# A change to a kernel

A Trainium2 kernel in Tile. Each change is traced through the code before it is run; then its result is given, and at the end why.

## The inputs

From the reference program:

~~~python
D_MODEL = 1024
BATCH = 1
SEQ = 512
DEPTH = 1
SC_WIDTH = D_MODEL // 4
SC_GROUPS = 4
SC_KERNEL = 3
SB_HEAD_DIM = 64
SB_HEADS = (D_MODEL // 4) // SB_HEAD_DIM
SB_WIDTH = SB_HEADS * SB_HEAD_DIM
SB_BLOCK = 128
SSM_INNER = D_MODEL // 2
SSM_HEAD_DIM = 64
SSM_HEADS = SSM_INNER // SSM_HEAD_DIM
SSM_GROUPS = 2
SSM_STATE = 64
SSM_CONV = 4
SSM_CHUNK = 256
SSM_CONV_DIM = SSM_INNER + 2 * SSM_GROUPS * SSM_STATE
N_BRANCH = 3
FFN_HIDDEN = -(-8 * D_MODEL // (3 * 256)) * 256
NORM_EPS = 1e-6
N_MOD = 6
PROJ_SIZES = (SC_WIDTH, SC_WIDTH, SC_WIDTH,
              SB_WIDTH, SB_WIDTH, SB_WIDTH,
              SSM_INNER, SSM_CONV_DIM, SSM_HEADS,
              D_MODEL, D_MODEL, D_MODEL)
IN_PROJ = sum(PROJ_SIZES)
kernel_name = "hybrid_shortconv_stickbreak_ssd_block"
_drawn_inputs = setup_inputs
def setup_inputs(seed: int = 0) -> dict:
    key = jax.random.key(seed)
    ks = jax.random.split(key, 24)
    f32 = jnp.float32
    def nrm(k, shape, fan_in):
        return jax.random.normal(k, shape, f32) * (fan_in ** -0.5)
    def gain(k, shape):
        return 1.0 + 0.05 * jax.random.normal(k, shape, f32)
    dt0 = jnp.exp(jax.random.uniform(ks[14], (DEPTH, SSM_HEADS), f32,
                                     jnp.log(1e-3), jnp.log(1e-1)))
    return {
        "x": jax.random.normal(ks[0], (BATCH, SEQ, D_MODEL), f32),
        "c": jax.random.normal(ks[1], (BATCH, D_MODEL), f32),
        "mod_w": nrm(ks[2], (DEPTH, D_MODEL, N_MOD * D_MODEL), D_MODEL),
        "mod_b": 0.02 * jax.random.normal(ks[3], (DEPTH, N_MOD * D_MODEL), f32),
        "g_pre_mix": gain(ks[4], (DEPTH, D_MODEL)),
        "g_post_mix": gain(ks[5], (DEPTH, D_MODEL)),
        "g_pre_ffn": gain(ks[6], (DEPTH, D_MODEL)),
        "g_post_ffn": gain(ks[7], (DEPTH, D_MODEL)),
        "w_in": nrm(ks[8], (DEPTH, D_MODEL, IN_PROJ), D_MODEL),
        "sc_conv_w": nrm(ks[9], (DEPTH, SC_KERNEL, SC_WIDTH), SC_KERNEL),
        "ssm_conv_w": nrm(ks[10], (DEPTH, SSM_CONV, SSM_CONV_DIM), SSM_CONV),
        "ssm_conv_b": 0.02 * jax.random.normal(ks[11], (DEPTH, SSM_CONV_DIM), f32),
        "ssm_dt_bias": dt0 + jnp.log(-jnp.expm1(-dt0)),
        "ssm_a_log": jnp.log(jax.random.uniform(ks[12], (DEPTH, SSM_HEADS), f32, 1.0, 16.0)),
        "ssm_d": 1.0 + 0.1 * jax.random.normal(ks[13], (DEPTH, SSM_HEADS), f32),
        "ssm_norm_w": gain(ks[15], (DEPTH, SSM_INNER)),
        "w_sc_out": nrm(ks[16], (DEPTH, SC_WIDTH, D_MODEL), SC_WIDTH),
        "w_sb_out": nrm(ks[17], (DEPTH, SB_WIDTH, D_MODEL), SB_WIDTH),
        "w_ssm_out": nrm(ks[18], (DEPTH, SSM_INNER, D_MODEL), SSM_INNER),
        "w_o": nrm(ks[19], (DEPTH, D_MODEL, D_MODEL), D_MODEL),
        "w_ffn_in": nrm(ks[20], (DEPTH, D_MODEL, 2 * FFN_HIDDEN), D_MODEL),
        "w_ffn_out": nrm(ks[21], (DEPTH, FFN_HIDDEN, D_MODEL), FFN_HIDDEN),
    }
def setup_inputs(seed=0):
    import zlib
    import numpy as np
    out = dict(_drawn_inputs(seed))
    spreads = {}
    factors = {'ssm_conv_b': 8.0, 'ssm_d': 8.0, 'ssm_norm_w': 5.535}
    for name, (base, spread) in spreads.items():
        noise = np.random.default_rng([zlib.crc32(name.encode()), seed]).standard_normal(out[name].shape)
        drawn = base * np.exp(spread * noise) if base else spread * noise
        out[name] = __import__('jax').numpy.asarray(drawn.astype(out[name].dtype))
    for name, factor in factors.items():
        out[name] = (out[name] * factor).astype(out[name].dtype)
    return out
~~~

## The kernel

This version passes the check below. Parts that the changes do not touch are left out, as marked.

~~~python
from contextlib import ExitStack
import concourse.bass as bass
import concourse.tile as tile
from concourse import mybir
from concourse._compat import with_exitstack
F32 = mybir.dt.float32
FR = mybir.dt.float32r
AF = mybir.ActivationFunctionType
ALU = mybir.AluOpType
PSUM = bass.MemoryType.PSUM
P = 128
T = 512
NTB = T // P
D = 1024
KD = D // P
FFN = 2816
MF = FFN // P
EPS = 1e-6
NT2 = 39
LOOK = 3
LATE = 3
DBG = None
C_SCB, C_SCC, C_SCX = 0, 256, 512
C_Q, C_K, C_V = 768, 1024, 1280
C_Z, C_XBC, C_DT = 1536, 2048, 2816
C_GATE = (2824, 3848, 4872)
@with_exitstack
def hybrid_block(ctx: ExitStack, tc, x, c, mod_w, mod_b, g_pre_mix, g_post_mix, g_pre_ffn,
                 g_post_ffn, w_in, sc_conv_w, ssm_conv_w, ssm_conv_b, ssm_dt_bias, ssm_a_log,
                 ssm_d, ssm_norm_w, w_sc_out, w_sb_out, w_ssm_out, w_o, w_ffn_in, w_ffn_out,
                 out):
    nc = tc.nc
    vec, act, pool, pe = nc.vector, nc.scalar, nc.gpsimd, nc.tensor
    x, out = x[0], out[0]
    mod_w, mod_b, w_in = mod_w[0], mod_b[0], w_in[0]
    w_o, w_ffn_in, w_ffn_out = w_o[0], w_ffn_in[0], w_ffn_out[0]
    w_sc_out, w_sb_out, w_ssm_out = w_sc_out[0], w_sb_out[0], w_ssm_out[0]
    cp = ctx.enter_context(tc.tile_pool(name="cp", bufs=1))
    wp = ctx.enter_context(tc.tile_pool(name="wp", bufs=4))
    sm = ctx.enter_context(tc.tile_pool(name="sm", bufs=2))
    gp = ctx.enter_context(tc.tile_pool(name="gp", bufs=1))
    ps = ctx.enter_context(tc.tile_pool(name="ps", bufs=8, space=PSUM))
    def bank(name):
        return ps.tile([P, 512], F32, tag="bank", name=name)
    def dbg(name, ap):
        if DBG is not None:
            DBG(nc, name, ap)
    def half(hf):
        return slice(hf * 512, hf * 512 + 512)
    def blk(tb):
        return slice(tb * P, (tb + 1) * P)
    act.preload_act_table_set("natural_log_exp_and_others")
    hh = gp.tile([P, KD, T], FR, tag="h_hi", name="hh")
    hl = gp.tile([P, KD, T], FR, tag="h_lo", name="hl")
    ma = ExitStack()
    tp = ma.enter_context(tc.tile_pool(name="tp", bufs=1))
    def t2(name, dt=F32):
        return tp.tile([P, 512], dt, tag="t2", name=name, bufs=NT2)
    c8 = cp.tile([P, KD], F32, name="c8")
    nc.scalar.dma_start(c8, c[0].rearrange("(p r) -> p r", r=KD))
    def raw_tile():
        return wp.tile([P, 2048], F32, tag="wraw", name="wraw", bufs=3)
    def load_start(k):
        mwt = raw_tile().rearrange("p (r j n) -> p r j n", r=KD, j=2)
        for j in range(2):
            nc.sync.dma_start(
                mwt[:, :, j, :],
                mod_w[:, j * D + k * P:j * D + (k + 1) * P].rearrange("(p r) n -> p r n", r=KD))
        return mwt
    mws = {0: load_start(0)}
    xn = [[t2("xn") for _ in range(2)] for _ in range(NTB)]
    for tb in range(NTB):
        for hf in range(2):
            nc.sync.dma_start(xn[tb][hf], x[blk(tb), half(hf)])
    rows = cp.tile([P, P], F32, name="rows")
    R_GMIX, R_MODB, R_SC, R_SSM, R_CB, R_NW = 0, 8, 32, 38, 62, 68
    early = ((R_GMIX, g_pre_mix), (R_MODB, mod_b[0:2 * D].unsqueeze(0)))
    late = ((R_SC, sc_conv_w[0]), (R_SSM, ssm_conv_w[0]), (R_CB, ssm_conv_b),
            (R_NW, ssm_norm_w))
    def load_rows(eng, parts):
        for r0, src in parts:
            s2 = src.rearrange("a (r q) -> (a r) q", q=P)
            r0 = r0 + 32 if r0 >= 32 else r0
            eng.dma_start(rows[r0:r0 + s2.shape[0], :], s2)
    load_rows(nc.scalar, early)
    eps_c = cp.tile([P, 1], F32, name="eps_c")
    pool.memset(eps_c, EPS)
    one_c = cp.tile([P, 1], F32, name="one_c")
    pool.memset(one_c, 1.0)
    ident = cp.tile([P, P], F32, name="ident")
    pool.memset(ident, 0.0)
    pool.affine_select(out=ident, in_=ident, compare_op=ALU.not_equal, fill=1.0, base=0,
                       pattern=[[-1, P]], channel_multiplier=1)
    ones = cp.tile([P, P], F32, name="ones")
    pool.memset(ones, 1.0)
    onesr = cp.tile([P, P], FR, name="onesr")
    pool.memset(onesr.bitcast(F32), 1.0)
    load_rows(nc.gpsimd, late)
    dtb = cp.tile([P, 8], F32, name="dtb")
    nc.gpsimd.dma_start(dtb, ssm_dt_bias[0].partition_broadcast(P))
    aneg = cp.tile([P, 8], F32, name="aneg")
    nc.gpsimd.dma_start(aneg, ssm_a_log[0].partition_broadcast(P))
    dsk = cp.tile([P, 8], F32, name="dsk")
    nc.gpsimd.dma_start(dsk, ssm_d[0].partition_broadcast(P))
    sc8 = cp.tile([P, KD], F32, name="sc8")
    act.activation(sc8, c8, AF.Exp, scale=-1.0)
    vec.tensor_scalar(sc8, sc8, 1.0, None, op0=ALU.add)
    vec.reciprocal(sc8, sc8)
    vec.tensor_tensor(sc8, sc8, c8, ALU.mult)
    def rstd_from(dst, ssum, n):
        act.activation(dst, ssum, AF.Ln, scale=1.0 / n, bias=eps_c)
        act.activation(dst, dst, AF.Exp, scale=-0.5)
    def split(hi, lo, src):
        act.copy(hi, src)
        vec.tensor_tensor(lo, src, hi.bitcast(F32), ALU.subtract)
    def mm3(o, whi, wlo, xhi, xlo, start, stop):
        pe.matmul(o, whi, xhi, start=start, stop=False)
        pe.matmul(o, whi, xlo, start=False, stop=False)
        pe.matmul(o, wlo, xhi, start=False, stop=stop)
    def sigm(dst, src):
        act.activation(dst, src, AF.Exp, scale=-1.0)
        act.activation(dst, dst, AF.Ln, bias=one_c)
        act.activation(dst, dst, AF.Exp, scale=-1.0)
    chunks, pieces, raws = [], [], []
    at = {"dma": 0, "split": 0, "use": 0, "raw": 0}
    def w_cols(src, c0, n=256):
        chunks.append(("cols", [[(0, KD, src[:, c0:c0 + n])]], n, n // P))
    def w_rows(src, k0, nk, fs, ncol):
        chunks.append(("rows", [[(0, nk, src[k0 * P:(k0 + nk) * P, fs])]], ncol,
                       nk * ncol // 1024))
    def load_chunk():
# ... lines 132 to 141 left out
        if kind == "mod":
            raws.append(got[0])
        for j in range(npc):
            for raw in got:
                pieces.append((kind, raw, ncol, j))
    def split_piece():
        while at["split"] >= len(pieces):
            load_chunk()
        kind, raw, ncol, j = pieces[at["split"]]
        n = {"cols": P, "v": 264, "rows": ncol}[kind]
        nk = {"cols": KD, "v": 2, "rows": 1024 // n}[kind]
        hi = wp.tile([P, 1024], FR, tag="whi", name="whi")[:, 0:nk * n]
        lo = wp.tile([P, 1024], FR, tag="wlo", name="wlo")[:, 0:nk * n]
# ... lines 155 to 157 left out
        if kind == "cols":
            split(hi, lo, raw[:, :, blk(j)])
        else:
            split(hi[:, :, 0:ncol], lo[:, :, 0:ncol], raw[:, ks, :])
        if kind == "v":
            split(hi[:, :, 256:264], lo[:, :, 256:264], wdr[:, ks, :])
        pieces[at["split"]] = (hi, lo)
        at["split"] += 1
    def piece():
        i = at["use"]
        at["use"] += 1
        while at["split"] < min(i + LOOK, n_pieces):
            split_piece()
        return pieces[i]
    def mod_chunk():
        i = at["raw"]
        at["raw"] += 1
        while len(raws) <= i:
            load_chunk()
        return raws[i]
    def mod_acc(acc, mw):
        vec.tensor_scalar(acc, mw[:, 0], sc8[:, 0:1], None, op0=ALU.mult)
        for r in range(1, KD):
            vec.scalar_tensor_tensor(acc, mw[:, r], sc8[:, r:r + 1], acc, op0=ALU.mult,
                                     op1=ALU.add)
    pv = bank("pv")
    pe.transpose(pv[:, 0:24], rows[0:24, :], ident[0:24, 0:24])
    V = cp.tile([P, 72], F32, name="V")
    vec.tensor_copy(V[:, 0:24], pv[:, 0:24])
    b1p = cp.tile([P, KD], F32, name="b1p")
    vec.tensor_scalar(b1p, V[:, R_MODB + 8:R_MODB + 16], 1.0, None, op0=ALU.add)
    def start_mod(k):
        mwt = mws.pop(k)
        acc = t2("smacc").rearrange("p (a n) -> p a n", a=2)
        mw2 = mwt.rearrange("p r j n -> p r (j n)")
        for r in range(KD):
            if r < 2:
                vec.tensor_scalar(acc[:, r, :], mw2[:, r], sc8[:, r:r + 1], None, op0=ALU.mult)
            else:
                vec.scalar_tensor_tensor(acc[:, r % 2, :], mw2[:, r], sc8[:, r:r + 1],
                                         acc[:, r % 2, :], op0=ALU.mult, op1=ALU.add)
        out_ = sm.tile([P, 256], F32, tag="macc", name="macc")
        vec.tensor_tensor(out_, acc[:, 0, :], acc[:, 1, :], ALU.add)
        return out_
    accs = {0: start_mod(0)}
    ss = sm.tile([P, NTB, 2], F32, name="ss1", bufs=1)
    rs = sm.tile([P, NTB], F32, name="rs1", bufs=1)
    for tb in range(NTB):
        for hf in range(2):
            sq = t2("sqx")
            act.activation(sq, xn[tb][hf], AF.Square, accum_out=ss[:, tb, hf:hf + 1])
        vec.tensor_tensor(rs[:, tb:tb + 1], ss[:, tb, 0:1], ss[:, tb, 1:2], ALU.add)
        rstd_from(rs[:, tb:tb + 1], rs[:, tb:tb + 1], D)
        vec.tensor_scalar(xn[tb][0], xn[tb][0], rs[:, tb:tb + 1], None, op0=ALU.mult)
    NX = 5
    XM = (4, 5, 0, 1, 2)
    px = {m: bank(f"xbc{m}") for m in XM}
    def start_h(k):
        pm = bank("pm")
        for j in range(2):
            pe.matmul(pm[:, j:j + 1], accs[k][:, blk(j)], ones[:, 0:1], start=True, stop=True)
        col = sm.tile([P, 2], F32, tag="mcol", name="mcol")
        vec.tensor_scalar(col[:, 0:1], pm[:, 0:1], V[:, R_MODB + k:R_MODB + k + 1], None,
                          op0=ALU.add)
        vec.tensor_scalar(col[:, 1:2], pm[:, 1:2], b1p[:, k:k + 1],
                          V[:, R_GMIX + k:R_GMIX + k + 1], op0=ALU.add, op1=ALU.mult)
        pt = bank("pt")
        for tb in range(NTB):
            pe.transpose(pt[:, blk(tb)], xn[tb][k // 4][:, blk(k % 4)], ident)
        h32 = t2("h32")
        act.activation(hh[:, k, :], pt, AF.Identity, scale=col[:, 1:2], bias=col[:, 0:1])
        act.activation(h32, pt, AF.Identity, scale=col[:, 1:2], bias=col[:, 0:1])
        vec.tensor_tensor(hl[:, k, :], h32, hh[:, k, :].bitcast(F32), ALU.subtract)
    def start_w(k):
        wr = tp.tile([P, NX * P], F32, tag="wxr", name="wxr", bufs=2)
        nc.sync.dma_start(wr[:, 0:2 * P], w_in[blk(k), C_XBC + 512:C_XBC + 768])
        nc.sync.dma_start(wr[:, 2 * P:], w_in[blk(k), C_XBC:C_XBC + (NX - 2) * P])
        wh = wp.tile([P, NX * P], FR, tag="whi", name="wxh")
        wl = wp.tile([P, NX * P], FR, tag="wlo", name="wxl")
        act.copy(wh, wr)
        pool.tensor_tensor(wl, wr, wh.bitcast(F32), ALU.subtract)
        return wh, wl
    ws = {0: start_w(0)}
    start_h(0)
    for k in range(KD):
        if k + 1 < KD:
            mws[k + 1] = load_start(k + 1)
            ws[k + 1] = start_w(k + 1)
            accs[k + 1] = start_mod(k + 1)
            if k == 1:
                for tb in range(NTB):
                    vec.tensor_scalar(xn[tb][1], xn[tb][1], rs[:, tb:tb + 1], None, op0=ALU.mult)
        wh, wl = ws.pop(k)
        def mms(i):
            mm3(px[XM[i]], wh[:, blk(i)], wl[:, blk(i)], hh[:, k, :], hl[:, k, :], k == 0,
                k == KD - 1)
        for i in range(NX):
            mms(i)
            if i == 2 and k + 1 < KD:
                start_h(k + 1)
    dbg("hh", hh.bitcast(F32))
    pv = bank("pv2")
    pe.transpose(pv[:, 32:72], rows[64:104, :], ident[64:104, 64:104])
    vec.tensor_copy(V[:, 32:72], pv[:, 32:72])
    ut = tp.tile([P, P], F32, name="ut")
    pool.affine_select(out=ut, in_=ones, compare_op=ALU.is_ge, fill=0.0, base=0,
                       pattern=[[1, P]], channel_multiplier=-1)
    negones = tp.tile([P, P], FR, name="negones")
    pool.memset(negones.bitcast(F32), -1.0)
    tmpt = t2("tmpt")
    pool.affine_select(out=tmpt[:, 0:P], in_=negones.bitcast(F32), compare_op=ALU.is_ge, fill=0.0,
                       base=0, pattern=[[-1, P]], channel_multiplier=1)
    negtri = tp.tile([P, P], FR, name="negtri")
    vec.tensor_copy(negtri, tmpt[:, 0:P])
    sel = tp.tile([40, 8, P], FR, name="sel")
    for q in range(2):
        s_ = t2("sel32")
        s4 = s_[0:40].rearrange("p (h t) -> p h t", h=4)
        pool.memset(s4, 0.0)
        for b in (0, -32):
            pool.affine_select(out=s4, in_=s4, compare_op=ALU.not_equal, fill=1.0,
                               base=b - 4 * q, pattern=[[-1, 4], [0, P]], channel_multiplier=1)
        vec.tensor_copy(sel[:, 4 * q:4 * q + 4, :], s4)
    act.activation(aneg, aneg, AF.Exp)
    vec.tensor_scalar(aneg, aneg, -1.0, None, op0=ALU.mult)
    dcol = cp.tile([P, 4], F32, name="dcol")
    d2 = dsk.rearrange("p (m e) -> p m e", e=2)
    vec.tensor_copy(dcol[0:64, :], d2[0:64, :, 0])
    vec.tensor_copy(dcol[64:128, :], d2[64:128, :, 1])
    x16 = gp.tile([P, 8, T], F32, tag="x16", name="xs")
    xs = [x16[:, m, :] for m in range(6)]
    vt = [x16[:, 6 + m, :] for m in range(2)]
    def ssm_conv(m, src):
        xp = tp.tile([P, T + 3], F32, tag="xp", name="xp", bufs=2)
        pool.memset(xp[:, 0:3], 0.0)
        act.copy(xp[:, 3:], src)
        cv = t2("cv")
        def wcol(k):
            return V[:, R_SSM + 6 * k + m:R_SSM + 6 * k + m + 1]
        vec.tensor_scalar(cv, xp[:, 3:], wcol(3), V[:, R_CB + m:R_CB + m + 1], op0=ALU.mult,
                          op1=ALU.add)
        for k in (2, 1, 0):
            vec.scalar_tensor_tensor(cv, xp[:, k:k + T], wcol(k), cv, op0=ALU.mult, op1=ALU.add)
        sigm(xs[m], cv)
        pool.tensor_tensor(xs[m], cv, xs[m], ALU.mult)
        dbg(f"xs{m}", xs[m])
    for m in XM:
        ssm_conv(m, px[m])
    def cm_tile(pt, w):
        for k in range(KD):
            mm3(pt, w[0][:, k, :], w[1][:, k, :], hh[:, k, :], hl[:, k, :], k == 0, k == KD - 1)
    def w_mod(part, q4):
        n0 = part * D + q4 * 256
        chunks.append(("mod", [[(0, KD, mod_w[:, n0:n0 + 256])]], 256, 0))
    def w_proj(mp):
        cs = slice(mp * 256, (mp + 1) * 256)
        chunks.append(("cols", [[(0, 2, w_sc_out[:, cs]), (2, 2, w_sb_out[:, cs]),
                                 (4, 4, w_ssm_out[:, cs])]], 256, 2))
    mods = [(p_, q4) for p_ in (2, 3, 4) for q4 in range(4)]
    MODS_AT = (1, 1, 2)
    w_cols(w_in, C_XBC + 384, P)
    chunks.append(("v", [[(0, KD, w_in[:, C_V:C_V + 256])]], 256, 4))
    for c0 in (C_Q, C_K, C_SCC, C_SCX, C_SCB, C_Z, C_Z + 256):
        w_cols(w_in, c0)
    for b in range(3):
        w_cols(w_in, C_GATE[b])
    nm = 0
    for mp in range(4):
        for b in range(3):
            if mp < 3:
                for _ in range(MODS_AT[b]):
                    w_mod(*mods[nm])
                    nm += 1
                w_cols(w_in, C_GATE[b] + (mp + 1) * 256)
        w_proj(mp)
    for _ in range(2):
        for kp in range(4):
            w_rows(w_o, 2 * kp, 2, slice(0, D), D)
    for mp in range(MF // 2):
        chunks.append(("cols", [[(0, KD, w_ffn_in[:, o + mp * 256:o + (mp + 1) * 256])]
                                for o in (0, FFN)], 256, 2))
    for hf in range(2):
        for k0 in range(0, MF, 4):
            w_rows(w_ffn_out, k0, min(4, MF - k0), half(hf), 512)
            if hf == 0 and k0 // 4 < 4:
                w_mod(5, k0 // 4)
    n_pieces = sum(ch[3] * len(ch[1]) for ch in chunks)
    dt = cp.tile([P, NTB, 8], F32, name="dt")
    wdr = cp.tile([P, KD, 8], F32, name="wdr")
    nc.gpsimd.dma_start(wdr, w_in[:, C_DT:C_DT + 8].rearrange("(k p) n -> p k n", p=P))
    px3 = bank("xbc3")
    cm_tile(px3, piece())
    pvts = [bank("pvt") for _ in range(NTB)]
    for k in range(KD):
        if k % 2 == 0:
            vh, vl = piece()
        for tb in range(NTB):
            mm3(pvts[tb][:, 0:264], hh[:, k, blk(tb)], hl[:, k, blk(tb)], vh[:, k % 2, :],
                vl[:, k % 2, :], k == 0, k == KD - 1)
    ssm_conv(3, px3)
    for tb in range(NTB):
        vec.tensor_tensor(dt[:, tb, :], pvts[tb][:, 256:264], dtb, ALU.add)
        act.copy(vt[tb // 2][:, (tb % 2) * 256:(tb % 2) * 256 + 256], pvts[tb][:, 0:256])
    def vblk(tb, h):
        return vt[tb // 2][:, (tb % 2) * 256 + h * 64:(tb % 2) * 256 + h * 64 + 64]
    def small(name):
        return sm.tile([P, NTB, 8], F32, tag="dts", name=name, bufs=4)
# ... lines 365 to 367 left out
    r_ = small("r_")
    vec.tensor_scalar(r_, e_, 2.0, None, op0=ALU.add)
    vec.reciprocal(r_, r_)
    vec.tensor_tensor(r_, r_, e_, ALU.mult)
    r2 = small("r2")
    vec.tensor_tensor(r2, r_, r_, ALU.mult)
    pl = small("pl")
    vec.tensor_scalar(pl, r2, 1.0 / 17.0, None, op0=ALU.mult)
    for n in (15, 13, 11, 9, 7, 5, 3):
        vec.scalar_tensor_tensor(pl, pl, 1.0 / n, r2, op0=ALU.add, op1=ALU.mult)
    vec.scalar_tensor_tensor(pl, pl, 1.0, r_, op0=ALU.add, op1=ALU.mult)
    vec.tensor_scalar(dt, dt, 0.0, None, op0=ALU.max)
    vec.scalar_tensor_tensor(dt, pl, 2.0, dt, op0=ALU.mult, op1=ALU.add)
    dbg("dt", dt)
    av = cp.tile([P, NTB, 8], F32, name="av")
    vec.tensor_tensor(av, dt, aneg.unsqueeze(1).to_broadcast([P, NTB, 8]), ALU.mult)
    qT = [t2("qT") for _ in range(2)]
    kz = [t2("kz") for _ in range(4)]
    for h in range(4):
        o = 64 - (h % 2) * 64
        pool.memset(kz[h][o:o + 64, :], 0.0)
    for m in range(2):
        pq = bank("pq")
# ... lines 391 to 399 left out
    def causal(t_):
        t4 = t_.rearrange("p (h t) -> p h t", h=4)
        pool.affine_select(out=t4, in_=t4, compare_op=ALU.is_gt, fill=0.0, base=0,
                           pattern=[[0, 4], [1, P]], channel_multiplier=-1)
# ... lines 404 to 470 left out
    def v8(t):
        return t.rearrange("p (h d) -> p h d", h=8)
    ys, zs = [], []
    yc16 = gp.tile([P, 8, T], FR, tag="x16", name="yc")
    ych = [yc16[:, m, :] for m in range(4)]
    ycl = [yc16[:, 4 + m, :] for m in range(4)]
    def ssd():
# ... lines 478 to 481 left out
        acs = cp.tile([P, 5, 8], F32, name="acs")
        tot = sm.tile([P, NTB, 8], F32, name="tot", bufs=1)
        vec.tensor_copy(tot, pa[:, 32:64].rearrange("p (a n) -> p a n", a=4))
        vec.tensor_copy(acs[:, 0:4, :], pa[:, 0:32].rearrange("p (a n) -> p a n", a=4))
        for tb in (1, 3):
# ... lines 487 to 489 left out
        for tb in range(NTB):
# ... lines 491 to 500 left out
        for tb in range(2):
            pe.transpose(ptb[:, tb * P:(tb + 1) * P], xs[4][:, tb * P:(tb + 1) * P], ident)
        btok = tp.tile([P, 2, P], F32, name="btok", bufs=1)
        act.copy(btok, ptb[:, 0:256].rearrange("p (a n) -> p a n", a=2))
        pr = bank("pr")
        for tb in range(NTB):
# ... lines 507 to 511 left out
        wend = sm.tile([P, 2, 8], F32, name="wend")
# ... lines 513 to 516 left out
        for tb in range(2):
# ... lines 518 to 574 left out
        def apply(h, py, decs, ce):
# ... lines 576 to 583 left out
            pe.matmul(py[rsl, 256:512], prev[:, h, :], ce[:, 0:256], start=False, stop=True,
                      skip_group_check=True)
            if h % 2:
                m = h // 2
                y = t2("ys")
                vec.scalar_tensor_tensor(y, xs[m], dcol[:, m:m + 1], py, op0=ALU.mult,
                                         op1=ALU.add)
                ys.append(y)
                dbg(f"ys{m}", y)
        queue, py = [], None
        for h in range(8):
            queue.append((h, decays(h)))
            yield
            if len(queue) > 1:
                h0, d = queue.pop(0)
                if h0 % 2 == 0:
                    py = bank("py")
                apply(h0, py, *d)
        apply(7, py, *queue.pop(0)[1])
        yield
        while len(zs) < 4:
            yield
        for g in range(2):
            sqs = []
            for j in range(2):
                m = 2 * g + j
                vec.tensor_tensor(ys[m], ys[m], zs[m], ALU.mult)
                sq = t2("sqy")
                act.activation(sq, ys[m], AF.Square)
                sh, sl = t2("sqh", FR), t2("sql", FR)
                split(sh, sl, sq)
                sqs += [sh, sl]
            yield
            pg = bank("pg")
            for j in range(4):
                pe.matmul(pg, onesr, sqs[j], start=(j == 0), stop=(j == 3))
            rg = t2("rg")
            rstd_from(rg, pg, 256)
            for j in range(2):
                m = 2 * g + j
                vec.scalar_tensor_tensor(ys[m], ys[m], V[:, R_NW + m:R_NW + m + 1], rg,
                                         op0=ALU.mult, op1=ALU.mult)
                split(ych[m], ycl[m], ys[m])
                dbg(f"yc{m}", ys[m])
        yield
    sides = []
    def pump():
        for g in list(sides):
            if next(g, "end") == "end":
                sides.remove(g)
    sides += [attention(), ssd()]
    yah = [t2("yah", FR) for _ in range(2)]
    yal = [t2("yal", FR) for _ in range(2)]
    cvs = []
    for m in range(2):
        p1 = bank("pscc")
        cm_tile(p1, piece())
        cc = t2("cc")
        act.copy(cc, p1)
        cvs.append(cc)
        pump()
    for m in range(2):
        p2 = bank("pscx")
        cm_tile(p2, piece())
        up = tp.tile([P, T + 3], F32, tag="xp", name="up", bufs=2)
        pool.memset(up[:, 0:2], 0.0)
        vec.tensor_tensor(up[:, 2:T + 2], p2, cvs[m], ALU.mult)
        cv = cvs[m]
        def wcol(k):
            return V[:, R_SC + 2 * k + m:R_SC + 2 * k + m + 1]
        vec.tensor_scalar(cv, up[:, 2:T + 2], wcol(2), None, op0=ALU.mult)
        for k in (1, 0):
            vec.scalar_tensor_tensor(cv, up[:, k:k + T], wcol(k), cv, op0=ALU.mult, op1=ALU.add)
        pump()
    for m in range(2):
        p3 = bank("pscb")
        cm_tile(p3, piece())
        vec.tensor_tensor(cvs[m], p3, cvs[m], ALU.mult)
        split(yah[m], yal[m], cvs[m])
        dbg(f"ya{m}", cvs[m])
        pump()
    for m in range(4):
        pz = bank("pzz")
# ... lines 667 to 669 left out
        vec.tensor_tensor(sg, sg, pz, ALU.mult)
        zs.append(sg)
        pump()
    def gate():
        pgt = bank("pgt")
        cm_tile(pgt, piece())
        gt = t2("gate")
        sigm(gt, pgt)
        pump()
        return gt
    gts = [gate() for _ in range(6)]
    while sides:
        pump()
    G1, SH, SC = ([t2(n) for _ in range(2)] for n in ("G1", "SH", "SC"))
    rows_of = {2: (G1, g_post_mix, 0.0), 3: (SH, None, 0.0), 4: (SC, g_pre_ffn, 1.0)}
    def mod_step(part, q4):
        dsts, gain, plus = rows_of[part]
        n0 = part * D + q4 * 256
        if gain is not None and q4 % 2 == 0:
            nc.gpsimd.dma_start(dsts[q4 // 2],
                                gain[0, q4 * 256:q4 * 256 + 512].partition_broadcast(P))
        dst = dsts[q4 // 2][:, (q4 % 2) * 256:(q4 % 2) * 256 + 256]
        brow = sm.tile([1, 256], F32, tag="brow", name="brow", bufs=2)
        nc.gpsimd.dma_start(brow, mod_b[n0:n0 + 256].unsqueeze(0))
        acc = sm.tile([P, 256], F32, tag="macc", name="macc2")
        mod_acc(acc, mod_chunk())
        vec.tensor_tensor(acc[0:1, :], acc[0:1, :], brow, ALU.add)
        ah = sm.tile([P, 256], FR, tag="mah", name="mah", bufs=1)
        al = sm.tile([P, 256], FR, tag="mal", name="mal", bufs=1)
        split(ah, al, acc)
        yield
        pm = bank("pmr")
        pe.matmul(pm[:, 0:256], onesr, ah, start=True, stop=False)
        pe.matmul(pm[:, 0:256], onesr, al, start=False, stop=True)
        if gain is None:
            act.copy(dst, pm[:, 0:256])
        else:
            vec.scalar_tensor_tensor(dst, pm[:, 0:256], plus, dst, op0=ALU.add, op1=ALU.mult)
    def mods_in_turn(steps):
        for st_ in steps:
            yield from mod_step(*st_)
            yield
    mh, ml = [], []
    nm = 0
    for mp in range(4):
        nxt = []
        for b in range(3):
            if mp < 3:
                n = MODS_AT[b]
                sides.append(mods_in_turn(mods[nm:nm + n]))
                nm += n
                nxt += [gate(), gate()]
                while sides:
                    pump()
        for j in range(2):
            m = 2 * mp + j
            hi, lo = piece()
            acc = None
            for b, (k0, nk, bh, bl) in enumerate(((0, 2, yah, yal), (2, 2, ybh, ybl),
                                                  (4, 4, ych, ycl))):
                pb = bank("pbr")
                for k in range(nk):
                    mm3(pb, hi[:, k0 + k, :], lo[:, k0 + k, :], bh[k], bl[k], k == 0,
                        k == nk - 1)
                gt = gts[2 * b + j]
                vec.tensor_tensor(gt, gt, pb, ALU.mult)
                if b:
                    vec.tensor_tensor(gt, gt, acc, ALU.add)
                acc = gt
            mh.append(t2("mh", FR))
            ml.append(t2("ml", FR))
            split(mh[m], ml[m], acc)
            dbg(f"mg{m}", acc)
        gts = nxt
    h2h = gp.tile([P, KD, T], FR, tag="h_hi", name="h2h")
    h2l = gp.tile([P, KD, T], FR, tag="h_lo", name="h2l")
    x1 = gp.tile([P, NTB, D], F32, tag="x16", name="x1")
    for tb in range(NTB):
        nc.gpsimd.dma_start(x1[:, tb, :], x[blk(tb), :])
    def wo_mm(pos, tb, w, k):
        for hf in range(2):
            mm3(pos[hf], mh[k][:, blk(tb)], ml[k][:, blk(tb)], w[0][:, 0, half(hf)],
                w[1][:, 0, half(hf)], k == 0, k == KD - 1)
    def x1_chain(tb, pos):
        st = sm.tile([P, 6], F32, tag="st", name="st", bufs=4)
        for hf in range(2):
            sq = t2("sq2")
            act.activation(sq, pos[hf], AF.Square, accum_out=st[:, hf:hf + 1])
        vec.tensor_tensor(st[:, 0:1], st[:, 0:1], st[:, 1:2], ALU.add)
        rstd_from(st[:, 2:3], st[:, 0:1], D)
        xms = []
        for hf in range(2):
            t_ = t2("t2k")
            xv = x1[:, tb, half(hf)]
            vec.scalar_tensor_tensor(t_, pos[hf], st[:, 2:3], G1[hf], op0=ALU.mult,
                                     op1=ALU.mult)
            vec.tensor_tensor(xv, xv, t_, ALU.add)
            act.activation(t_, xv, AF.Square, accum_out=st[:, 3 + hf:4 + hf])
            xm = t2("xm")
            pool.tensor_tensor(xm, xv, SC[hf], ALU.mult)
            xms.append(xm)
        vec.tensor_tensor(st[:, 3:4], st[:, 3:4], st[:, 4:5], ALU.add)
        rstd_from(st[:, 5:6], st[:, 3:4], D)
        for hf in range(2):
            vec.scalar_tensor_tensor(xms[hf], xms[hf], st[:, 5:6], SH[hf], op0=ALU.mult,
                                     op1=ALU.add)
        return xms
    def h2_tiles(tb, xms):
        for q in range(2):
            pt = bank("pt2")
            for j in range(4):
                pe.transpose(pt[:, blk(j)], xms[q][:, blk(j)], ident)
            p3 = pt.rearrange("p (k t) -> p k t", k=4)
            dst = slice(4 * q, 4 * q + 4)
            act.copy(h2h[:, dst, blk(tb)], p3)
            vec.tensor_tensor(h2l[:, dst, blk(tb)], p3, h2h[:, dst, blk(tb)].bitcast(F32),
                              ALU.subtract)
    todo = []
    for tp2 in range(2):
        tbs = (2 * tp2, 2 * tp2 + 1)
        pos = {tb: [bank("pwo") for _ in range(2)] for tb in tbs}
        ws = {}
# ... lines 792 to 797 left out
        for k in range(KD - LATE, KD):
            ws[k] = piece()
        for tb in tbs:
            for k in range(KD - LATE, KD):
                wo_mm(pos[tb], tb, ws[k], k)
            todo.append((tb, x1_chain(tb, pos[tb])))
    def ffn_mm(pt, w, ts, first, last):
        for k in range(KD):
            mm3(pt[:, ts], w[0][:, k, :], w[1][:, k, :], h2h[:, k, ts], h2l[:, k, ts], k == 0,
                k == KD - 1)
# ... lines 808 to 810 left out
    for i in range(4):
        pf[i], fw[i] = bank("pf"), piece()
        ffn_mm(pf[i], fw[i], lo_t, True, False)
        if i == 1:
            h2_tiles(*todo.pop(0))
    h2_tiles(*todo.pop(0))
    dbg("x1", x1)
    ma.close()
    fp = ctx.enter_context(tc.tile_pool(name="fp", bufs=1))
    fq = ctx.enter_context(tc.tile_pool(name="fq", bufs=2))
    fh = fp.tile([P, MF, T], FR, name="fh")
    fl = fp.tile([P, MF, T], FR, name="fl")
    for i in range(4):
        ffn_mm(pf[i], fw[i], hi_t, False, True)
    for m in range(MF):
        if m < 2:
            pg, pu = pf[2 * m], pf[2 * m + 1]
        else:
            pg, pu = bank("pfg"), bank("pfu")
            for pt in (pg, pu):
                ffn_mm(pt, piece(), all_t, True, True)
        f = fq.tile([P, T], F32, tag="f", name="f")
        sigm(f, pg)
        vec.tensor_tensor(f, f, pg, ALU.mult)
        vec.tensor_tensor(f, f, pu, ALU.mult)
        split(fh[:, m, :], fl[:, m, :], f)
    so = sm.tile([P, NTB, 4], F32, name="so", bufs=1)
    y0 = gp.tile([P, NTB, 512], F32, tag="h_hi", name="y0")
    tt = gp.tile([P, 8, 512], F32, tag="h_lo", name="tt")
    G2 = [tt[:, 0, :], tt[:, 1, :]]
    rows_of[5] = (G2, g_post_ffn, 0.0)
    def fo_mm(o, tb, w, k0):
        for k in range(2):
            mm3(o, fh[:, k0 + k, blk(tb)], fl[:, k0 + k, blk(tb)], w[0][:, k, :], w[1][:, k, :],
                k0 + k == 0, k0 + k == MF - 1)
    NPF = MF // 2
    for hf in range(2):
        acc = [bank(f"pfo{tb}") for tb in range(NTB)]
        ws = {}
        for i in range(NPF - LATE):
            w = piece()
            for tb in range(NTB):
                fo_mm(acc[tb], tb, w, 2 * i)
            if hf == 0:
                if i == 0:
                    sides.append(mods_in_turn([(5, q4) for q4 in range(4)]))
                pump()
        for i in range(NPF - LATE, NPF):
            ws[i] = piece()
        for tb in range(NTB):
            for i in range(NPF - LATE, NPF):
                fo_mm(acc[tb], tb, ws[i], 2 * i)
            act.activation(tt[:, 2 + tb, :], acc[tb], AF.Square, accum_out=so[:, tb, hf:hf + 1])
            if hf == 0:
                vec.tensor_tensor(y0[:, tb, :], acc[tb], G2[0], ALU.mult)
                continue
            xa, xb = x1[:, tb, 0:512], x1[:, tb, 512:1024]
            y1 = tt[:, 6 + tb % 2, :]
            vec.tensor_tensor(y1, acc[tb], G2[1], ALU.mult)
            vec.tensor_tensor(so[:, tb, 2:3], so[:, tb, 0:1], so[:, tb, 1:2], ALU.add)
            rstd_from(so[:, tb, 3:4], so[:, tb, 2:3], D)
            vec.scalar_tensor_tensor(xa, y0[:, tb, :], so[:, tb, 3:4], xa, op0=ALU.mult,
                                     op1=ALU.add)
            nc.sync.dma_start(out[blk(tb), 0:512], xa)
            vec.scalar_tensor_tensor(xb, y1, so[:, tb, 3:4], xb, op0=ALU.mult, op1=ALU.add)
            nc.scalar.dma_start(out[blk(tb), 512:1024], xb)
_INS = ['x', 'c', 'mod_w', 'mod_b', 'g_pre_mix', 'g_post_mix', 'g_pre_ffn', 'g_post_ffn', 'w_in',
        'sc_conv_w', 'ssm_conv_w', 'ssm_conv_b', 'ssm_dt_bias', 'ssm_a_log', 'ssm_d',
        'ssm_norm_w', 'w_sc_out', 'w_sb_out', 'w_ssm_out', 'w_o', 'w_ffn_in', 'w_ffn_out']
_OUTS = [((1, 512, 1024), 'float32')]
def kernel(**inputs):
    import numpy as _np
    import concourse.bacc as _bacc
    from concourse.bass_utils import run_bass_kernel_spmd as _run
    nc = _bacc.Bacc("TRN2", target_bir_lowering=False, num_devices=1)
    arrays, args = {}, []
    for name in _INS:
        a = _np.ascontiguousarray(inputs[name])
        arrays[f"in_{name}_dram"] = a
        args.append(nc.dram_tensor(f"in_{name}_dram", a.shape, mybir.dt.from_np(a.dtype),
                                   kind="ExternalInput").ap())
    for i, (shape, dtype) in enumerate(_OUTS):
        args.append(nc.dram_tensor(f"out_{i}_dram", shape, mybir.dt.from_np(_np.dtype(dtype)),
# ... lines 894 to 896 left out
    r = _run(nc, [arrays], core_ids=[0])
    return r.results[0]["out_0_dram"]
~~~

## The check

Each version is built for the chip and then run in the instruction-level simulator with its race detector on. The run must end, and the outputs must be finite and agree with the reference within bounds. A version can fail by a data race, a semaphore race, a deadlock, NaN or inf, wrong values, a read of memory that it has not written, or a refusal by the build. The simulator fills memory that was never written with NaN and refuses most reads of bytes that still belong to an earlier tile. Tile gives a tile its slot at its first write; tiles of one tag take their slots in the order in which the code first writes them, while other ready work may be reordered; a deadlock over slots is found when the kernel is built.

## Change 1, to the kernel above

~~~diff
--- before.py
+++ after.py
@@ -68,8 +68,18 @@
                 mod_w[:, j * D + k * P:j * D + (k + 1) * P].rearrange("(p r) n -> p r n", r=KD))
         return mwt
     mws = {0: load_start(0)}
+    NX = 5
+    XM = (4, 5, 0, 1, 2)
+    def load_wx(k):
+        wr = tp.tile([P, NX * P], F32, tag="wxr", name="wxr", bufs=2)
+        nc.sync.dma_start(wr[:, 0:2 * P], w_in[blk(k), C_XBC + 512:C_XBC + 768])
+        nc.sync.dma_start(wr[:, 2 * P:], w_in[blk(k), C_XBC:C_XBC + (NX - 2) * P])
+        return wr
+    wrs = {}
     xn = [[t2("xn") for _ in range(2)] for _ in range(NTB)]
     for tb in range(NTB):
+        if tb == NTB - 1:
+            wrs[0] = load_wx(0)
         for hf in range(2):
             nc.sync.dma_start(xn[tb][hf], x[blk(tb), half(hf)])
     rows = cp.tile([P, P], F32, name="rows")
@@ -199,18 +209,30 @@
         out_ = sm.tile([P, 256], F32, tag="macc", name="macc")
         vec.tensor_tensor(out_, acc[:, 0, :], acc[:, 1, :], ALU.add)
         return out_
+    def start_w(k):
+        wr = wrs.pop(k)
+        wh = wp.tile([P, NX * P], FR, tag="whi", name="wxh")
+        wl = wp.tile([P, NX * P], FR, tag="wlo", name="wxl")
+        act.copy(wh, wr)
+        pool.tensor_tensor(wl, wr, wh.bitcast(F32), ALU.subtract)
+        return wh, wl
     accs = {0: start_mod(0)}
     ss = sm.tile([P, NTB, 2], F32, name="ss1", bufs=1)
     rs = sm.tile([P, NTB], F32, name="rs1", bufs=1)
+    ws = {}
     for tb in range(NTB):
+        if tb == NTB - 1:
+            ws[0] = start_w(0)
         for hf in range(2):
             sq = t2("sqx")
-            act.activation(sq, xn[tb][hf], AF.Square, accum_out=ss[:, tb, hf:hf + 1])
+            if hf == 0 or tb < NTB - 1:
+                act.activation(sq, xn[tb][hf], AF.Square, accum_out=ss[:, tb, hf:hf + 1])
+            else:
+                vec.scalar_tensor_tensor(sq, xn[tb][hf], 1.0, xn[tb][hf], op0=ALU.mult,
+                                         op1=ALU.mult, accum_out=ss[:, tb, hf:hf + 1])
         vec.tensor_tensor(rs[:, tb:tb + 1], ss[:, tb, 0:1], ss[:, tb, 1:2], ALU.add)
         rstd_from(rs[:, tb:tb + 1], rs[:, tb:tb + 1], D)
         vec.tensor_scalar(xn[tb][0], xn[tb][0], rs[:, tb:tb + 1], None, op0=ALU.mult)
-    NX = 5
-    XM = (4, 5, 0, 1, 2)
     px = {m: bank(f"xbc{m}") for m in XM}
     def start_h(k):
         pm = bank("pm")
@@ -228,33 +250,27 @@
         act.activation(hh[:, k, :], pt, AF.Identity, scale=col[:, 1:2], bias=col[:, 0:1])
         act.activation(h32, pt, AF.Identity, scale=col[:, 1:2], bias=col[:, 0:1])
         vec.tensor_tensor(hl[:, k, :], h32, hh[:, k, :].bitcast(F32), ALU.subtract)
-    def start_w(k):
-        wr = tp.tile([P, NX * P], F32, tag="wxr", name="wxr", bufs=2)
-        nc.sync.dma_start(wr[:, 0:2 * P], w_in[blk(k), C_XBC + 512:C_XBC + 768])
-        nc.sync.dma_start(wr[:, 2 * P:], w_in[blk(k), C_XBC:C_XBC + (NX - 2) * P])
-        wh = wp.tile([P, NX * P], FR, tag="whi", name="wxh")
-        wl = wp.tile([P, NX * P], FR, tag="wlo", name="wxl")
-        act.copy(wh, wr)
-        pool.tensor_tensor(wl, wr, wh.bitcast(F32), ALU.subtract)
-        return wh, wl
-    ws = {0: start_w(0)}
     start_h(0)
+    mws[1] = load_start(1)
+    accs[1] = start_mod(1)
     for k in range(KD):
         if k + 1 < KD:
-            mws[k + 1] = load_start(k + 1)
+            wrs[k + 1] = load_wx(k + 1)
             ws[k + 1] = start_w(k + 1)
-            accs[k + 1] = start_mod(k + 1)
-            if k == 1:
-                for tb in range(NTB):
-                    vec.tensor_scalar(xn[tb][1], xn[tb][1], rs[:, tb:tb + 1], None, op0=ALU.mult)
+        if k + 2 < KD:
+            mws[k + 2] = load_start(k + 2)
         wh, wl = ws.pop(k)
-        def mms(i):
+        for i in range(NX):
             mm3(px[XM[i]], wh[:, blk(i)], wl[:, blk(i)], hh[:, k, :], hl[:, k, :], k == 0,
                 k == KD - 1)
-        for i in range(NX):
-            mms(i)
-            if i == 2 and k + 1 < KD:
+            if i == 1 and k + 1 < KD:
+                if k == 2:
+                    for tb in range(NTB):
+                        vec.tensor_scalar(xn[tb][1], xn[tb][1], rs[:, tb:tb + 1], None,
+                                          op0=ALU.mult)
                 start_h(k + 1)
+                if k + 2 < KD:
+                    accs[k + 2] = start_mod(k + 2)
     dbg("hh", hh.bitcast(F32))
     pv = bank("pv2")
     pe.transpose(pv[:, 32:72], rows[64:104, :], ident[64:104, 64:104])
@@ -323,12 +339,12 @@
         w_cols(w_in, C_GATE[b])
     nm = 0
     for mp in range(4):
-        for b in range(3):
+        for j in range(3):
             if mp < 3:
-                for _ in range(MODS_AT[b]):
+                w_cols(w_in, C_GATE[j] + (mp + 1) * 256)
+                for _ in range((2, 1, 1)[j]):
                     w_mod(*mods[nm])
                     nm += 1
-                w_cols(w_in, C_GATE[b] + (mp + 1) * 256)
         w_proj(mp)
     for _ in range(2):
         for kp in range(4):
@@ -641,7 +657,7 @@
         cc = t2("cc")
         act.copy(cc, p1)
         cvs.append(cc)
-        pump()
+    pump()
     for m in range(2):
         p2 = bank("pscx")
         cm_tile(p2, piece())
@@ -682,45 +698,48 @@
         pump()
     G1, SH, SC = ([t2(n) for _ in range(2)] for n in ("G1", "SH", "SC"))
     rows_of = {2: (G1, g_post_mix, 0.0), 3: (SH, None, 0.0), 4: (SC, g_pre_ffn, 1.0)}
-    def mod_step(part, q4):
-        dsts, gain, plus = rows_of[part]
-        n0 = part * D + q4 * 256
-        if gain is not None and q4 % 2 == 0:
-            nc.gpsimd.dma_start(dsts[q4 // 2],
-                                gain[0, q4 * 256:q4 * 256 + 512].partition_broadcast(P))
-        dst = dsts[q4 // 2][:, (q4 % 2) * 256:(q4 % 2) * 256 + 256]
-        brow = sm.tile([1, 256], F32, tag="brow", name="brow", bufs=2)
-        nc.gpsimd.dma_start(brow, mod_b[n0:n0 + 256].unsqueeze(0))
-        acc = sm.tile([P, 256], F32, tag="macc", name="macc2")
-        mod_acc(acc, mod_chunk())
-        vec.tensor_tensor(acc[0:1, :], acc[0:1, :], brow, ALU.add)
-        ah = sm.tile([P, 256], FR, tag="mah", name="mah", bufs=1)
-        al = sm.tile([P, 256], FR, tag="mal", name="mal", bufs=1)
-        split(ah, al, acc)
+    def mods_in_turn(steps, rest):
+        def sums(part, q4):
+            dsts, gain, plus = rows_of[part]
+            n0 = part * D + q4 * 256
+            if gain is not None and q4 % 2 == 0:
+                nc.gpsimd.dma_start(dsts[q4 // 2],
+                                    gain[0, q4 * 256:q4 * 256 + 512].partition_broadcast(P))
+            brow = sm.tile([1, 256], F32, tag="brow", name="brow", bufs=2)
+            nc.gpsimd.dma_start(brow, mod_b[n0:n0 + 256].unsqueeze(0))
+            acc = sm.tile([P, 256], F32, tag="macc", name="macc2")
+            mod_acc(acc, mod_chunk())
+            vec.tensor_tensor(acc[0:1, :], acc[0:1, :], brow, ALU.add)
+            am = sm.tile([P, 2, 256], FR, tag="mah", name="mah", bufs=1)
+            split(am[:, 0, :], am[:, 1, :], acc)
+            return am
+        def row(part, q4, am):
+            dsts, gain, plus = rows_of[part]
+            dst = dsts[q4 // 2][:, (q4 % 2) * 256:(q4 % 2) * 256 + 256]
+            pm = bank("pmr")
+            pe.matmul(pm[:, 0:256], onesr, am[:, 0, :], start=True, stop=False)
+            pe.matmul(pm[:, 0:256], onesr, am[:, 1, :], start=False, stop=True)
+            if gain is None:
+                act.copy(dst, pm[:, 0:256])
+            else:
+                vec.scalar_tensor_tensor(dst, pm[:, 0:256], plus, dst, op0=ALU.add,
+                                         op1=ALU.mult)
+        last = None
+        for n, st_ in enumerate(steps):
+            if last is not None:
+                row(*last)
+            last = st_ + (sums(*st_),)
+            yield
+            if rest and n % 2:
+                yield
         yield
-        pm = bank("pmr")
-        pe.matmul(pm[:, 0:256], onesr, ah, start=True, stop=False)
-        pe.matmul(pm[:, 0:256], onesr, al, start=False, stop=True)
-        if gain is None:
-            act.copy(dst, pm[:, 0:256])
-        else:
-            vec.scalar_tensor_tensor(dst, pm[:, 0:256], plus, dst, op0=ALU.add, op1=ALU.mult)
-    def mods_in_turn(steps):
-        for st_ in steps:
-            yield from mod_step(*st_)
-            yield
+        row(*last)
     mh, ml = [], []
-    nm = 0
+    sides.append(mods_in_turn(mods, True))
     for mp in range(4):
         nxt = []
-        for b in range(3):
-            if mp < 3:
-                n = MODS_AT[b]
-                sides.append(mods_in_turn(mods[nm:nm + n]))
-                nm += n
-                nxt += [gate(), gate()]
-                while sides:
-                    pump()
+        if mp < 3:
+            nxt = [gate() for _ in range(6)]
         for j in range(2):
             m = 2 * mp + j
             hi, lo = piece()
@@ -853,7 +872,7 @@
                 fo_mm(acc[tb], tb, w, 2 * i)
             if hf == 0:
                 if i == 0:
-                    sides.append(mods_in_turn([(5, q4) for q4 in range(4)]))
+                    sides.append(mods_in_turn([(5, q4) for q4 in range(4)], False))
                 pump()
         for i in range(NPF - LATE, NPF):
             ws[i] = piece()
~~~

### Trace

1. Hunks in the diff's order.
 a. `NX`, `XM`, `load_wx` move up. `wrs[0]` is loaded before the last two `xn` DMAs. Tag `wxr`, bufs=2.
 b. `start_w` now takes `wrs.pop(k)`, and `ws[0]` is made at `tb == 3` (tags `whi`, `wlo`). The square of `xn[3][1]` moves to `vec.scalar_tensor_tensor` with `accum_out`.
 c. The k loop: `mws[1]` and `accs[1]` come before it; inside it `mws[k+2]`, `accs[k+2]`, and `start_h(k+1)` at `i == 1`. Tags `wraw`, `macc`, `t2` (the `smacc` tiles), `bank`.
 d. Chunk order: a gate chunk first, then 2, 1, 1 mod chunks.
 e. One `pump()` after the `pscc` loop instead of one per trip.
 f. `mod_step` becomes `sums` and `row` in one generator; `mah`+`mal` become one `[P, 2, 256]` tile `am`, tag `mah`, bufs=1.
 g. All 12 mods go in one side, `mods_in_turn(mods, True)`; the `while sides: pump()` after the gates is removed. The FFN mods pass `False`.

2. Hunk a/b. Is every name there in time? `load_wx` uses `tp`, `w_in`, `blk` and `C_XBC`, all defined above it. The two DMAs fill columns 0:256 and 256:640 of a 640-column tile, so `act.copy(wh, wr)` reads written bytes. `wxr` order is 0, 1, 2, ..., raw 0 is read by `start_w(0)` before `load_wx(1)`, and each later raw is read by `start_w(k+1)` right after `load_wx(k+1)`, so two slots suffice. Settled by `wr = wrs.pop(k)`.

3. The vector square. `xn[3][1]` is read twice as an SBUF input with 1.0 as an immediate; both inputs start in partition 0, so the different-quadrant hang in the Trainium skill's VectorE page cannot arise. The product is fp32, and the accumulator goes to `ss[:, 3, 1:2]`, read by the following `tensor_tensor`. The Trainium skill does not say which reduction this form's accumulator uses. A sum is the natural reading; some risk stays here.

4. The k loop. Before it: `accs[0]` is read by `start_h(0)`, then `accs[1]` is written. k=0: `mws[2]` loads; at i=1 `start_h(1)` reads `accs[1]`, then `accs[2]` is written. k=3: `start_h(4)` reads `xn[tb][1]`, scaled at k=2. k=6: no load, `start_h(7)` reads `accs[7]`, made at k=5. k=7: neither. At most two `macc` tiles are live in two slots, and `mws[k+2]` is consumed in the trip that loads it, within three `wraw` slots. Five `xbc` banks plus `pm` and `pt` make seven of eight. `start_h(k+1)` at i=1 writes `hh[:, k+1]`, not the `hh[:, k]` being read. Nothing wrong here.

5. Chunk order, trip mp=0. Gate pieces look 3 ahead. At the first gate, piece 3 forces mod0, mod1 and gate chunk 1 to be loaded: raws chunk0, mod0, mod1, then chunk1 in chunk0's slot after its second split, which is already written in the code. Gates 1 and 2 consume mod0 and mod1 in their pumps. Gate 3 loads mod2 and chunk2; gate 5 loads mod3 and the projection chunk, with mod2 consumed in gate 4's pump. No tile in the tag waits on a later one.

6. `am`, bufs=1. Within one generator `row(n)` is coded before `sums(n+1)`, so the only slot is read before it is rewritten. Space is the same, 2 x 256 fp32 against two tiles of 256.

7. Is the generator finished before its rows are used? Count yields with `rest` True.
 - pump 1: `sums(0)`, yield. pump 2: `row(0)`, `sums(1)`, yield. pump 3: the rest yield, since n=1 is odd.
 - pump 4: `row(1)`, `sums(2)`. pump 5: `row(2)`, `sums(3)`. pump 6: rest.
 Six pumps therefore do four steps, so 12 steps take 18 pumps; pump 17 does `row(10)`, `sums(11)` and pump 18 stops at the rest yield of n=11. After that come the bare `yield` and `row(*last)`: pump 19 reaches the yield and pump 20 would issue row 11.

8. How many pumps are there? `gate()` pumps once; `nxt = [gate() for _ in range(6)]` runs for mp 0, 1, 2: 18 pumps. At mp=3 there is none, and the draining `while sides: pump()` was removed. The printed lines of the projection loop, `x1_chain` and `h2_tiles` have no pump. Six lines are left out in the `w_o` loop (792 to 797) and three near `ffn_mm`; they are unchanged, and in the old code `sides` was empty there, so nothing printed gives them a reason to pump. The next printed pump is in the FFN-out loop.

9. Consequence for values. Step 11 is `(4, 3)`, whose `dst` is `SC[1][:, 256:512]`. The gain DMA at q4=2 wrote all 512 columns of `SC[1]`, so those bytes are written: they hold `g_pre_ffn` only. `pool.tensor_tensor(xm, xv, SC[hf], ALU.mult)` in `x1_chain` thus takes the gain without `(1 + scale)` for 256 channels. Taken alone, that is wrong values by a large factor, not an unwritten read.

10. Where does `row(*last)` land? In the FFN-out loop at i=0 the new side is appended and `pump()` takes the old one to pump 19. At i=1, pump 20 issues `row(4, 3, am)`: two matmuls into a new `pmr` bank, then `vec.scalar_tensor_tensor(dst, pm[:, 0:256], plus, dst, ...)`, which reads and writes `SC[1]`. `SC[1]` is a `t2` tile of pool `tp`, and `ma.close()` has run before `fp` opened and `fh`, `fl` took space.

11. Can that order be scheduled? A tile's release depends on all its accessors, so `SC[1]` stays unreleased until this late row is done. `fh` and `fl` (2 x 22 x 512 x 4 = 90112 bytes a partition) are placed after `tp` is closed, and their first write must await the release of the `t2` tiles beneath.
 The row needs a `pmr` bank. Tiles of tag `bank` are first written in code order, and the four `pfo` banks come before `pmr`. Their first matmul is `fo_mm(acc[tb], tb, w, 0)`, which reads `fh[:, 0]`. So `fh` waits for `SC[1]`, `SC[1]` for the row, the row for `pmr` after `pfo`, and `pfo` for `fh`. That closes a cycle, provided `fh` or `fl` lies over `tp`'s bytes or the pool's release waits as a whole.

12. The old `am` as well: at i=0 the new side's `sums(5, 0)` asks for the single `mah` slot while the old `am` is still to be read by the row at i=1. That write waits for the same row, so it hangs on the cycle too; without the cycle it would only be late.

13. Hunk e: dropping one pump in the `pscc` loop delays the sides, but the later pumps and `while sides: pump()` before `G1` still drain them. The attention body is partly left out; no fault follows from the printed lines.

14. Weighing. Steps 2, 4, 5 and 6 close, and step 3 leaves a small doubt. The generator is two pumps short, certain on the printed lines. Its last row is issued after its target's pool is closed, and the waits then form a cycle which the build would meet before any run could show the wrong SC row. If the builder let the late access through, wrong values from step 9 would follow; a refusal of a closed-pool tile is the other possibility. The forecast is a deadlock over slots, found when the kernel is built.

Verdict before the run: it deadlocks (chance of passing: 4 in 100).

### Result

The version deadlocked.

~~~text
DeadlockException: Deadlock detected!
Tile brow_5573 (needed by I-5574, InstDMACopy from kernel.py::709) is waiting for a slot of tag 'brow' (without tag= or offset=, a tile's tag is its name) of pool 'sm' (bufs=2); all of that tag's slots are held by brow_5470, brow_5521.
Tile tt_5432 (needed by I-5469, InstDMACopy from kernel.py::706) is waiting for a slot of tag 'h_lo' of pool 'gp' (bufs=1); all of that tag's slots are held by h2l_3387.
Tile pfg_4208 (needed by I-4214, InstMatmult from kernel.py::127) is waiting for a slot of tag 'bank' of pool 'ps' (bufs=8); all of that tag's slots are held by pf_3803, pf_3832, pf_3875, pf_3908, pfg_4072, pfg_4138, pfu_4073, pfu_4139.
Tile whi_4280 (needed by I-4282, InstTensorCopy from kernel.py::124) is waiting for a slot of tag 'whi' (without tag= or offset=, a tile's tag is its name) of pool 'wp' (bufs=4); all of that tag's slots are held by whi_4144, whi_4172, whi_4210, whi_4238.
Tile wraw_4414 (needed by I-4415, InstDMACopy from kernel.py::150) is waiting for a slot of tag 'wraw' (without tag= or offset=, a tile's tag is its name) of pool 'wp' (bufs=3); all of that tag's slots are held by wraw_4276, wraw_4278, wraw_4412.
If the tiles on a line above must be live at the same time, raise bufs= for their tag or give some of them another tag.
  line 914, in kernel: with tile.TileContext(nc) as tc:
~~~

## Trying a fix

Steps 7, 8 and 11 found this: the 18 gate pumps fall two short. The eight held banks, `pf_3803` to `pfu_4139`, and `pfg_4208` fit FFN work held behind `tp`'s release; `tt_5432` and `brow_5573` queue further on. `SC` must be finished before `x1_chain`.

~~~diff
--- before.py
+++ after.py
@@ -761,4 +761,6 @@
             dbg(f"mg{m}", acc)
         gts = nxt
+    while sides:
+        pump()
     h2h = gp.tile([P, KD, T], FR, tag="h_hi", name="h2h")
     h2l = gp.tile([P, KD, T], FR, tag="h_lo", name="h2l")
~~~

The drain issues pumps 19 and 20 before `x1_chain` reads `SC[1]` and before `ma.close()`. All 12 mod chunks are already consumed by pump 17, so no weight order changes, and the row needs one bank. The FFN side needs 6 pumps of its 8. No tile is added. What remains is the vector square's accumulator and the left-out attention lines, neither yet proved by a run; both look sound. Chance of passing: 88 in 100.

The patched version passed the check.

The pass confirms that the drain after the `mp` loop ends the deadlock that the build found; the patched version then ran in the simulator and was not run on a chip. It cures the fault: calls 19 and 20 come before `x1_chain`, while `tp` is open. It gives up no printed overlap and no part of the change. The FFN side ends by itself at its sixth call of eight. The other hunks passed only together.

## Why change 1 failed

The rule that decides the case is that by default a pool's bytes come free only after every accessor of its tiles, including one coded after `ma.close()`, while tiles of one tag take their slots in code order. The order within a tag is in the check's description; that the release waits for the pool as a whole is inferred from the message. The late row writes `SC[1]` in pool `tp`, and its `pmr` bank comes after every `pf`, `pfg` and `pfu` bank and the first four `pfo` banks.

Step 11 puts the blocked write at `fh`. The message shows the stop earlier, with all four `pf` banks still held: their readers write only `f`, whose pool `fq` opens after `ma.close()`, so `f` likely cannot be placed where `tp` stood. The message does not name that wait.

Before the change, `while sides: pump()` after each pair of gates finished every row of parts 2 to 4 before the pool closed.

On a chip. The build stops while the instructions are being ordered, so no program exists and nothing reaches a chip.

The trace in hindsight. The forecast of a deadlock was right, by the real cause. Steps 7, 8 and 10 decided it and hold. Step 11 closed its cycle through `pfo` and `fh`, which is later than the stop that the message shows; a wait at `fh` alone would have let the `pf` banks go, since `f` has two slots. That step's overlap of `fh` with `tp` was a guess, which the message fits but does not name. Step 8 rested partly on left-out lines; the deadlock and its repair by one drain support it. Step 9's second fault, `SC[1]` read without its scale, was not run by itself; the patched version lacks it, since the drain precedes `x1_chain`. Step 3's accumulator doubt is settled in the simulator by the pass of the patched version.

To carry over. When a change merges side generators or removes a drain loop, count the `next` calls each generator needs against the pumps left before its results are read and before the pool of its target tiles is closed.
